# A change to a kernel

A Trainium2 kernel in Tile. Each change is traced through the code before it is run; then its result is given, and at the end why.

## The inputs

From the reference program:

~~~python
D_MODEL = 1024
BATCH = 1
SEQ = 256
DEPTH = 1
DEC_BATCH = 1
DEC_SEQ = 1024
PAST_LEN = 128
RET_HEADS = 4
RET_DK = 256
RET_DV = 256
RET_QK_W = RET_HEADS * RET_DK
RET_V_W = RET_HEADS * RET_DV
RET_CHUNK = 128
ROPE_BASE = 10000.0
POOL_WINDOWS = (2, 4, 8, 16)
POOL_GROUPS = 4
POOL_GW = 256
POOL_W = POOL_GROUPS * POOL_GW
MEM_TOKENS = 256
MEM_HEADS = 4
MEM_HD = 256
MEM_W = MEM_HEADS * MEM_HD
N_BRANCH = 3
D_FF = 2816
CONV_W = 3
EPS = 1e-6
IN_SPLITS = (RET_QK_W, 2 * RET_QK_W, 2 * RET_QK_W + RET_V_W, 2 * RET_QK_W + 2 * RET_V_W,
             2 * RET_QK_W + 2 * RET_V_W + POOL_W, 2 * RET_QK_W + 2 * RET_V_W + POOL_W + MEM_W)
IN_COLS = 2 * RET_QK_W + 2 * RET_V_W + POOL_W + MEM_W + N_BRANCH * D_MODEL
kernel_name = "hybrid_retention_pool_memory_encoder"
_drawn_inputs = setup_inputs
def setup_inputs(seed: int = 0) -> dict:
    key = jax.random.key(seed)
    ks = jax.random.split(key, 26)
    f32 = jnp.float32
    def nrm(k, shape, scale):
        return jax.random.normal(k, shape, f32) * scale
    def gain(k, shape):
        return 1.0 + 0.05 * jax.random.normal(k, shape, f32)
    decay_base = jnp.log(2.0 ** (5.0 + jnp.arange(RET_HEADS, dtype=f32)) - 1.0)
    L = DEPTH
    return {
        "x_prompt": nrm(ks[0], (BATCH, SEQ, D_MODEL), 1.0),
        "x_sample": nrm(ks[1], (DEC_BATCH, DEC_SEQ, D_MODEL), 1.0),
        "mem_prompt": nrm(ks[2], (BATCH, MEM_TOKENS, D_MODEL), 1.0),
        "mem_sample": nrm(ks[3], (DEC_BATCH, MEM_TOKENS, D_MODEL), 1.0),
        "g_mix_pre": gain(ks[4], (L, D_MODEL)),
        "g_mix_post": gain(ks[5], (L, D_MODEL)),
        "g_mem": gain(ks[6], (L, D_MODEL)),
        "w_in": nrm(ks[7], (L, D_MODEL, IN_COLS), D_MODEL ** -0.5),
        "decay_fwd": decay_base[None, :] + 0.1 * jax.random.normal(ks[8], (L, RET_HEADS), f32),
        "decay_bwd": decay_base[None, :] + 0.1 * jax.random.normal(ks[9], (L, RET_HEADS), f32),
        "ret_gn": gain(ks[10], (L, RET_V_W)),
        "w_ret_out": nrm(ks[11], (L, RET_V_W, D_MODEL), RET_V_W ** -0.5),
        "pool_w": nrm(ks[12], (L, POOL_GROUPS, POOL_GW, POOL_GW), POOL_GW ** -0.5),
        "pool_scale": gain(ks[13], (L, POOL_W)),
        "w_pool_out": nrm(ks[14], (L, POOL_W, D_MODEL), POOL_W ** -0.5),
        "w_mem_kv": nrm(ks[15], (L, D_MODEL, 2 * MEM_W), D_MODEL ** -0.5),
        "w_mem_out": nrm(ks[16], (L, MEM_W, D_MODEL), MEM_W ** -0.5),
        "w_o": nrm(ks[17], (L, D_MODEL, D_MODEL), D_MODEL ** -0.5),
        "g_ffn_pre": gain(ks[18], (L, D_MODEL)),
        "g_ffn_post": gain(ks[19], (L, D_MODEL)),
        "w_up": nrm(ks[20], (L, D_MODEL, 2 * D_FF), D_MODEL ** -0.5),
        "conv_w": nrm(ks[21], (L, CONV_W, 2 * D_FF), CONV_W ** -0.5),
        "conv_b": nrm(ks[22], (L, 2 * D_FF), 0.02),
        "w_down": nrm(ks[23], (L, D_FF, D_MODEL), D_FF ** -0.5),
    }
def setup_inputs(seed=0):
    import zlib
    import numpy as np
    out = dict(_drawn_inputs(seed))
    spreads = {}
    factors = {'g_mem': 8.0, 'conv_b': 3.553, 'ret_gn': 8.0, 'pool_scale': 8.0}
    for name, (base, spread) in spreads.items():
        noise = np.random.default_rng([zlib.crc32(name.encode()), seed]).standard_normal(out[name].shape)
        drawn = base * np.exp(spread * noise) if base else spread * noise
        out[name] = __import__('jax').numpy.asarray(drawn.astype(out[name].dtype))
    for name, factor in factors.items():
        out[name] = (out[name] * factor).astype(out[name].dtype)
    return out
~~~

## The kernel

This version passes the check below. Parts that the changes do not touch are left out, as marked.

~~~python
from contextlib import ExitStack
import concourse.bass as bass
import concourse.tile as tile
from concourse import mybir
from concourse._compat import with_exitstack
from concourse.masks import make_identity
F32 = mybir.dt.float32
F32R = mybir.dt.float32r
I32 = mybir.dt.int32
AF = mybir.ActivationFunctionType
ALU = mybir.AluOpType
AX = mybir.AxisListType
PSUM = bass.MemoryType.PSUM
DRAM = bass.MemoryType.DRAM
P = 128
D = 1024
TP = 256
TS = 1024
T = TP + TS
KC = D // P
NT = T // P
H = 4
HD = 256
MEM = 256
TM = 2 * MEM
C = 256
NCH = T // C
DFF = 2816
NF = DFF // P
# ... lines 30 to 35 stand in the diff
SLOT = 2 * T
PK = {}
_o = 0
for _n, _w in (("g_mix_pre", KC), ("g_mem", KC), ("g_ffn_pre", KC), ("ret_gn", KC), ("pool_scale", KC),
               ("conv_w", 2 * NF * 3), ("conv_b", 2 * NF), ("decay_fwd", H), ("decay_bwd", H)):
    PK[_n] = (_o, _w)
    _o += _w
PK_W = _o
# ... lines 44 to 50 left out
class Weights:
    RAW, RING = 2, 4
    def __init__(self, nc, pool, srcs):
        self.nc, self.pool, self.srcs = nc, pool, srcs
        self.raw, self.hl = {}, {}
        self.n_load = self.n_split = self.n_taken = self.n_done = 0
        self.limit = self.load_limit = len(srcs)
    def load(self):
        if self.n_load < self.load_limit and self.n_load < self.n_split + self.RAW:
            t = self.pool.tile([P, 1024], F32, tag="wr", name="wr", bufs=self.RAW)
            self.nc.sync.dma_start(out=t, in_=self.srcs[self.n_load])
            self.raw[self.n_load] = t
            self.n_load += 1
    def split(self):
        if not self.can_split():
            return
        if self.n_split >= self.n_load:
            self.load()
        h = self.pool.tile([P, 1024], F32R, tag="wh", name="wh", bufs=self.RING)
        l = self.pool.tile([P, 1024], F32R, tag="wl", name="wl", bufs=self.RING)
        self.split_to(h[:], l[:])
        self.hl[self.n_split - 1] = (h, l)
    def split_to(self, h, l):
        r = self.raw.pop(self.n_split)
        self.nc.scalar.activation(h, r[:], AF.Copy)
        self.nc.vector.tensor_tensor(out=l, in0=r[:], in1=h.bitcast(F32), op=ALU.subtract)
        self.n_split += 1
        self.load()
    def tick(self):
        self.load()
        self.split()
    def take(self, n=1):
        self.n_done = self.n_taken
        while self.n_split < self.n_taken + n:
            self.split()
        out = [self.hl.pop(self.n_taken + i) for i in range(n)]
        self.n_taken += n
        while self.n_split < self.n_taken + 2 and self.can_split():
            self.split()
        return out
    def can_split(self):
        return self.n_split < min(self.limit, self.load_limit, self.n_done + self.RING)
@with_exitstack
def encoder(ctx: ExitStack, tc: tile.TileContext, a: dict):
    nc = tc.nc
    const = ctx.enter_context(tc.tile_pool(name="const", bufs=1))
    dram = ctx.enter_context(tc.tile_pool(name="scratch", bufs=1, space=DRAM))
    tiny = ctx.enter_context(tc.tile_pool(name="tiny", bufs=1))
    wpool = ctx.enter_context(tc.tile_pool(name="w", bufs=1, side="right"))
    big = ctx.enter_context(tc.tile_pool(name="big", bufs=1))
    ctx.enter_context(tc.manual_schedule())
    slots = {"n": 0, "bx": None}
    def slot(shape, dt=F32R):
        n = slots["n"]
        slots["n"] += 1
        pool, tag, bufs = (big, "b", 8) if n % 10 < 8 else (slots["bx"], "bx", 2)
# ... lines 107 to 112 left out
        if len(shape) > 1:
            v = v.rearrange(f"p ({' '.join(names)}) -> p {' '.join(names)}",
                            **{k: s for k, s in zip(names[1:], shape[1:])})
        return v
    def hilo(src, hi, lo, scale=None):
        if scale is None:
            nc.scalar.activation(hi, src, AF.Copy)
            nc.vector.tensor_tensor(out=lo, in0=src, in1=hi.bitcast(F32), op=ALU.subtract)
        else:
            nc.scalar.activation(hi, src, AF.Copy, scale=scale)
            nc.vector.scalar_tensor_tensor(out=lo, in0=src, scalar=scale, in1=hi.bitcast(F32),
                                           op0=ALU.mult, op1=ALU.subtract)
# ... lines 125 to 128 left out
    def rsqrt(pool, v, n, mul):
# ... lines 130 to 132 left out
        nc.vector.tensor_scalar(out=x, in0=v, scalar1=mul, scalar2=EPS, op0=ALU.mult, op1=ALU.add)
        nc.vector.tensor_scalar(out=y[:].bitcast(I32), in0=x[:].bitcast(I32), scalar1=1, scalar2=None,
                                op0=ALU.logical_shift_right)
        nc.vector.tensor_scalar(out=y[:].bitcast(I32), in0=y[:].bitcast(I32), scalar1=-1.0,
                                scalar2=float(0x5F3759DF), op0=ALU.mult, op1=ALU.add)
        for _ in range(3):
            nc.vector.tensor_tensor(out=t, in0=y[:], in1=y[:], op=ALU.mult)
            nc.vector.scalar_tensor_tensor(out=t, in0=t[:], scalar=-0.5, in1=x[:], op0=ALU.mult, op1=ALU.mult)
            nc.vector.scalar_tensor_tensor(out=y, in0=t[:], scalar=1.5, in1=y[:], op0=ALU.add, op1=ALU.mult)
        return y
    def rsqrt_act(pool, v, between=None):
# ... lines 144 to 152 left out
        nc.vector.scalar_tensor_tensor(out=y, in0=t[:], scalar=1.5, in1=y[:], op0=ALU.add, op1=ALU.mult)
        return y
    w_in = a["w_in"]
    srcs = [a["w_kv"][i] for i in range(16)]
# ... lines 157 to 178 left out
    for _ in range(2):
        srcs += [a["w_down"][i] for i in range(NF)]
    ws = Weights(nc, wpool, srcs)
    wo_at = up_at - KC
    ws.limit = wo_at
# ... lines 184 to 190 left out
    def col(name, i=0, n=1):
        o, _ = PK[name]
        return pk[:, o + i:o + i + n]
# ... lines 194 to 203 left out
    om_d = [dram.tile([P, 2, T], F32, name=f"omd{h}") for h in range(H)]
# ... lines 205 to 208 left out
    h2_d = dram.tile([P, KC, T], F32, name="h2d")
    fg_d = [dram.tile([P, T], F32, name=f"fgd{i}") for i in range(NF)]
    bg = []
    def sums():
        lag = 2
        def stage(i, q):
            u, v = (a["w_up"][n].rearrange("p (a b) -> p a b", b=512) for n in (q, NF + q))
            both = lambda x: x.unsqueeze(1).to_broadcast([P, 2, 512])
            s12, s34 = s12_d[q], s34_d[q]
# ... lines 218 to 235 left out
    def tick(step=True):
# ... lines 237 to 261 left out
    def mmb(*shape):
        return bank(ps_mm, shape, "mm", "mm")
# ... lines 264 to 286 left out
    def load_x(src, n=D, eng=nc.gpsimd):
# ... lines 288 to 303 left out
    def x_stats():
# ... lines 305 to 314 left out
        xrs = rsqrt(s0, xss[:], NT, 1.0 / D)
        for c in range(4):
            rs[c] = load_x(a["xT"][:, c, :], T)
        yield
        yield
        xrb = s0.tile([P, T], F32, name="xrb")
        for o, n in GROUPS:
# ... lines 322 to 326 left out
        def scale(c):
            if c < KC:
                nc.vector.tensor_tensor(out=rs[c], in0=rs[c][:], in1=xrb[:], op=ALU.mult)
        scale(0)
        for c in range(KC):
            scale(c + 1)
            r = rs.pop(c)
            s = slot([2, T])
            hilo(r[:], s[:, 0, :], s[:, 1, :], col("g_mix_pre", c))
            hT.append(s)
            if c + 4 < KC:
                rs[c + 4] = load_x(a["xT"][:, c + 4, :], T)
# ... lines 339 to 345 left out
    def decay_tables():
        d = col("decay_fwd", 0, 2 * H)
# ... lines 348 to 351 left out
        nc.vector.tensor_scalar(out=s, in0=u[:], scalar1=2.0, scalar2=None, op0=ALU.add)
# ... lines 353 to 355 left out
        nc.vector.tensor_scalar(out=r, in0=s2[:], scalar1=2.0 / 19, scalar2=2.0 / 17, op0=ALU.mult, op1=ALU.add)
        for k in range(7, -1, -1):
            nc.vector.tensor_tensor(out=r, in0=r[:], in1=s2[:], op=ALU.mult)
            nc.vector.tensor_scalar(out=r, in0=r[:], scalar1=2.0 / (2 * k + 1), scalar2=None, op0=ALU.add)
# ... lines 360 to 363 left out
        nc.scalar.activation(cdec, lg[:], AF.Exp, scale=float(C))
        for h in range(H):
            for dr in range(2):
                sc = lg[:, dr * H + h:dr * H + h + 1]
                nc.scalar.activation(qdec[:, dr, h, :], kcol("cmi" if dr else "ip1"), AF.Exp, scale=sc)
                nc.scalar.activation(kdec[:, dr, h, :], kcol("j" if dr else "cm1j"), AF.Exp, scale=sc)
# ... lines 370 to 374 left out
        for h in range(H):
            dt = dtab[:, h].rearrange("p a b -> p (a b)")
            nc.vector.tensor_scalar(out=dt, in0=rel[:, 0, :], scalar1=lg[:, h:h + 1], scalar2=None, op0=ALU.mult)
            nc.vector.scalar_tensor_tensor(out=dt, in0=rel[:, 1, :], scalar=lg[:, H + h:H + h + 1], in1=dt,
                                           op0=ALU.mult, op1=ALU.add)
# ... lines 380 to 383 left out
    bg.append(mem_stats())
    bg.append(x_stats())
    bg.append(decay_tables())
    with tc.tile_pool(name="st0", bufs=3) as stp:
        done = []
        for m in range(8):
            (wh, wl), = ws.take()
            b = (chb if m % 2 else mmb)(TM)
            for c in range(KC):
                mm3(b, wh[:, c * P:(c + 1) * P], wl[:, c * P:(c + 1) * P], memT[c][:, 0, :], memT[c][:, 1, :],
                    c == 0, c == KC - 1)
            done.append((m, b))
# ... lines 396 to 408 left out
        for h in range(H):
            w2 = ws.take(2)
            for j in range(2):
                b = mmb(2, HD)
                for i in range(2):
                    ts = slice((2 * j + i) * P, (2 * j + i + 1) * P)
                    for c in range(KC):
                        wh, wl = (w[:, (c % 4) * HD:(c % 4 + 1) * HD] for w in w2[c // 4])
                        mm3(b[:, i, :], memT[c][:, 0, ts], memT[c][:, 1, ts], wh, wl, c == 0, c == KC - 1)
                o = stp.tile([P, TM], F32, tag="st", name="st")
                for i in range(2):
                    nc.scalar.activation(o[:, i * HD:(i + 1) * HD], b[:, i, :], AF.Copy,
                                         scale=mrs[:, 2 * j + i:2 * j + i + 1])
                nc.gpsimd.dma_start(out=vm_d[h][:, 2 * j:2 * j + 2, :],
                                    in_=o[:].rearrange("p (a b) -> p a b", b=HD))
                tick()
    drain()
    p0.close()
    def fm_groups(wh, wl, src, groups=GROUPS):
        for o, n in groups:
            b = mmb(n)
            for c in range(KC):
# ... lines 431 to 443 stand in the diff
    mq_done = set()
    def mem_chain():
        jobs = [(h, j) for h in range(H) for j in range(NCH)]
        kraw, vraw, khl, vhl, qs, pr, pt = {}, {}, {}, {}, {}, {}, {}
        def load_k(h):
            kraw[h] = mp.tile([P, 2, TM], F32, tag="kraw", name="kraw")
            nc.sync.dma_start(out=kraw[h], in_=km_d[h][:])
# ... lines 451 to 453 left out
        def split_k(h):
            t = khl[h] = mp.tile([P, 2, 2, TM], F32R, tag="khl", name="khl")
            hilo(kraw.pop(h)[:], t[:, 0], t[:, 1])
            if h + 1 < H:
                load_k(h + 1)
        def split_v(h):
            t = vhl[h] = mp.tile([P, 2, 4, HD], F32R, tag="vhl", name="vhl")
            hilo(vraw.pop(h)[:], t[:, 0], t[:, 1])
            if h + 1 < H:
                load_v(h + 1)
        def split_q(n):
            h, j = jobs[n]
            t = qs[n] = mp.tile([P, 2, 2, C], F32R, tag="qhl", name="qhl", bufs=2)
            hilo(mq[h][:, :, j * C:(j + 1) * C], t[:, 0], t[:, 1])
        def scores(n):
            h, j = jobs[n]
            q, k, mo = qs.pop(n), khl[h], (MEM if j else 0)
            b = chb(2, MEM)
            for i in range(2):
                for d in range(2):
                    ts = slice(i * P, (i + 1) * P)
# ... lines 475 to 482 left out
            for i in range(2):
                nc.scalar.activation(e[:, i, :], b[:, i, :], AF.Exp, scale=HD ** -0.5, bias=mx[:, i:i + 1],
# ... lines 485 to 489 left out
        def transp(n):
            e = pr.pop(n)
# ... lines 492 to 496 left out
            hilo(b, t[:, 0], t[:, 1])
        def pv(n):
            h, j = jobs[n]
            t, v, mo = pt.pop(n), vhl[h], (2 if j else 0)
            b = chb(2, C)
            for d in range(2):
                ds = slice(d * P, (d + 1) * P)
# ... lines 504 to 507 left out
            nc.scalar.activation(o, b, AF.Copy)
            nc.gpsimd.dma_start(out=om_d[h][:, :, j * C:(j + 1) * C], in_=o[:])
        load_k(0)
        load_v(0)
        for _ in range(4):
# ... lines 513 to 515 left out
        while 0 not in mq:
# ... lines 517 to 521 left out
        while t < n + 2:
# ... lines 523 to 529 left out
            if t < n:
                scores(t)
                if t + 1 < n:
# ... lines 533 to 535 left out
                    while h not in mq:
                        yield
                    split_q(t + 1)
                    if j == NCH - 1:
                        mq_done.add(h)
            t += 1
            yield
    bg.append(mem_chain())
    summing[0] = sums()
    for h in range(H):
        while h >= 2 and h - 2 not in mq_done:
            tick()
        t = mp.tile([P, 2, T], F32, tag="mq", name="mq", bufs=2)
        for e in range(2):
            (wh, wl), = ws.take()
            for o, n, b in fm_groups(wh, wl, hT):
                nc.vector.tensor_copy(t[:, e, o:o + n], b)
                if e == 1 and o == GROUPS[-1][0]:
                    mq[h] = t
                tick()
    for h in range(H):
        w2 = ws.take(2)
        for j in range(NCH):
            b = mmb(2, HD)
            for i in range(2):
                ts = slice((2 * j + i) * P, (2 * j + i + 1) * P)
                for c in range(KC):
                    wh, wl = (w[:, (c % 4) * HD:(c % 4 + 1) * HD] for w in w2[c // 4])
# ... lines 564 to 575 left out
    def pool_chain():
        pieces = ((PAD, 0, TP), (PAD + TP + PAD, TP, TS))
        for g, w in enumerate(WINDOWS):
# ... lines 579 to 584 left out
            for c in range(2):
# ... lines 586 to 588 left out
                cur, lo, hi = x, PAD - 8, PW - PAD + 7
                step = 1
                while step < w:
# ... lines 592 to 596 left out
                    else:
                        k = step // 2
                        lo, hi = lo + k, hi - k
# ... lines 600 to 640 left out
        (wh, wl), = ws.take()
# ... lines 642 to 655 left out
        for (o, n, b1), (_, _, b2) in zip(fm_groups(*w2[0], hT), fm_groups(*w2[1], hT)):
# ... lines 657 to 675 left out
    def state_chain(sp):
# ... lines 677 to 679 left out
        def load(n):
            if n < len(jobs):
                h, c = jobs[n]
                kr[n] = sp.tile([P, 2, C], F32, tag="k1", name="k1", bufs=2)
                vr[n] = sp.tile([P, 2, HD], F32, tag="v1", name="v1", bufs=2)
                nc.sync.dma_start(out=kr[n], in_=k_d[h][:, c])
                nc.sync.dma_start(out=vr[n], in_=v_d[h][:, c])
# ... lines 687 to 701 left out
        def product(n):
            h, c = jobs[n]
            k, (drs, v) = kt.pop(n), vt.pop(n)
            lo, hi = drs[0], drs[-1] + 1
            bs = [chb(hi - lo, HD) for _ in range(2)]
            for d in range(2):
                ds = slice(d * P, (d + 1) * P)
                for i in range(2):
                    mm3(bs[d], k[:, 0, i, ds], k[:, 1, i, ds], v[:, 0, i, lo:hi, :], v[:, 1, i, lo:hi, :],
                        i == 0, i == 1)
            for dr in drs:
                cd = cdec[:, dr * H + h:dr * H + h + 1]
                s = sp.tile([P, 2, HD], F32, tag=f"sb{c}" if dr else "sf", name="s", bufs=1 if dr else 2)
                for d in range(2):
                    b = bs[d][:, dr - lo, :]
                    if dr or c == 1:
                        nc.scalar.activation(s[:, d, :], b, AF.Copy)
                    else:
                        nc.vector.scalar_tensor_tensor(out=s[:, d, :], in0=sf[h][:, d, :], scalar=cd, in1=b,
                                                       op0=ALU.mult, op1=ALU.add)
                if dr == 0:
                    sf[h] = s
                    nc.gpsimd.dma_start(out=st_d[h][:, c - 1], in_=s[:])
                else:
                    sb[c] = s
                    if c == NCH - 1:
                        nc.gpsimd.dma_start(out=st_d[h][:, 5], in_=s[:])
                        for c2 in (NCH - 2, NCH - 3):
                            nc.vector.scalar_tensor_tensor(out=sb[c2], in0=sb[c2 + 1][:], scalar=cd, in1=sb[c2][:],
                                                           op0=ALU.mult, op1=ALU.add)
                            nc.gpsimd.dma_start(out=st_d[h][:, 3 + c2 - 2], in_=sb[c2][:])
        load(0)
        load(1)
        for _ in range(4):
# ... lines 736 to 743 left out
    with tc.tile_pool(name="rgp", bufs=1) as rp:
# ... lines 745 to 756 left out
    def ret_chain(rp):
# ... lines 758 to 761 left out
        def load(n):
            if n >= len(jobs):
                return
            h, c = jobs[n]
            r = raw[n] = {}
            for nm, src in (("q", q_d[h][:, c]), ("k", k_d[h][:, c]), ("v", v_d[h][:, c])):
                r[nm] = rp.tile([P, 2, C], F32, tag=f"{nm}r", name="qkvr")
                nc.sync.dma_start(out=r[nm], in_=src)
            r["g"] = rp.tile([P, 2, C], F32, tag="gr", name="gr", bufs=3)
            nc.sync.dma_start(out=r["g"], in_=g_d[h][:, :, c * C:(c + 1) * C])
# ... lines 772 to 779 left out
        def split(n):
# ... lines 781 to 783 left out
            for nm in ("k", "q", "v"):
                q[nm] = rp.tile([P, 2, 2, C], F32R, tag=f"{nm}hl", name="qkvhl", bufs=1 if nm == "k" else 2)
                hilo(raw[n][nm][:], q[nm][:, 0], q[nm][:, 1])
        def scores(n):
# ... lines 788 to 790 left out
            for j in range(2):
                js = slice(j * P, (j + 1) * P)
# ... lines 793 to 797 left out
            hilo(s[:], t[:, 0], t[:, 1])
            if sides(c):
                u = sts[n] = rp.tile([P, 2, 2, 2, HD], F32R, tag="shl", name="shl")
                for dr in sides(c):
                    hilo(raw[n][dr][:], u[:, 0, :, dr, :], u[:, 1, :, dr, :])
        def output(n):
            h, c = jobs[n]
            q, v, t = qkv[n]["q"], qkv[n]["v"], st.pop(n)
            bi = chb(2, HD)
            for i in range(2):
                ts = slice(i * P, (i + 1) * P)
# ... lines 809 to 811 left out
            src = bi
            drs = sides(c)
            if drs:
                s = sts.pop(n)
                lo, hi = drs[0], drs[-1] + 1
                nc.scalar.activation(y, bi, AF.Copy)
                src = y
                for i in range(2):
                    ts = slice(i * P, (i + 1) * P)
                    b = chb(hi - lo, HD)
                    for d in range(2):
                        mm3(b, q[:, 0, d, ts], q[:, 1, d, ts], s[:, 0, d, lo:hi, :], s[:, 1, d, lo:hi, :],
                            d == 0, d == 1)
                    for dr in drs:
                        nc.vector.scalar_tensor_tensor(out=y[:, i, :], in0=b[:, dr - lo, :],
                                                       scalar=qdec[:, dr, h, i:i + 1], in1=y[:, i, :],
                                                       op0=ALU.mult, op1=ALU.add)
            bs = tiny.tile([P, 2, 6], F32, tag="bs", name="bs")
            ag = tiny.tile([P, 2, 2], F32, tag="ag", name="ag")
            for i in range(2):
                nc.vector.bn_stats(out=bs[:, i, :], in_=src[:, i, :])
                nc.vector.bn_aggr(out=ag[:, i, :], in_=bs[:, i, :])
            rs = rsqrt(tiny, ag[:, :, 1], 2, 1.0)
            for i in range(2):
                nc.vector.tensor_scalar(out=y[:, i, :], in0=src[:, i, :], scalar1=ag[:, i, 0:1],
                                        scalar2=rs[:, i:i + 1], op0=ALU.subtract, op1=ALU.mult)
        def transp(n):
            h, c = jobs[n]
            y = yn.pop(n)
# ... lines 841 to 845 left out
            nc.vector.tensor_tensor(out=o, in0=b, in1=raw.pop(n)["g"][:], op=ALU.mult)
            nc.gpsimd.dma_start(out=yr_d[h][:, :, c * C:(c + 1) * C], in_=o[:])
        load(0)
# ... lines 849 to 852 left out
        load(1)
        yield
        for n in range(len(jobs)):
# ... lines 856 to 862 left out
            load(n + 2)
# ... lines 864 to 866 left out
    def gate_unit(m, pool, step):
        (wh, wl), = ws.take()
        for o, n, b in fm_groups(wh, wl, hT):
            gate_out(m, pool, o, n, b)
            tick(step and (n == 512 or m == 0))
# ... lines 872 to 875 left out
    rs_ = ExitStack()
    rp = rs_.enter_context(tc.tile_pool(name="rtp", bufs=1))
    bg.append(ret_chain(rp))
    m = 0
    while bg:
        gate_unit(m, rp, True)
        m += 1
    rs_.close()
    ds.close()
    rights = ExitStack()
    slots["bx"] = rights.enter_context(tc.tile_pool(name="bx", bufs=1, side="right"))
    lp = rights.enter_context(tc.tile_pool(name="lhs", bufs=1, side="right"))
# ... lines 888 to 894 stand in the diff
        if n == 512:
            return op.tile([P, 512], F32, tag="h2s", name="h2s", bufs=2)
        return op.tile([P, 256], F32, tag="gate256", name="gate256")
    def load_branch(src, cs):
        out = []
        for c in cs:
            s = slot([2, T])
            for o in (0, T // 2):
                r = xtile()
                nc.sync.dma_start(out=r[:, 0:T // 2], in_=src[c // 2][:, c % 2, o:o + T // 2])
                hilo(r[:, 0:T // 2], s[:, 0, o:o + T // 2], s[:, 1, o:o + T // 2])
            out.append(s)
        return out
    def load_wo(n):
        out = []
        while ws.n_split < wo_at:
            ws.split()
        for _ in range(n):
            s = slot([2, D])
            if ws.n_split >= ws.n_load:
                ws.load()
            ws.split_to(s[:, 0, :], s[:, 1, :])
            out.append(s)
        return out
    def gain(src):
        t = op.tile([P, D], F32, tag="gpost", name="gpost")
        nc.sync.dma_start(out=t, in_=src.to_broadcast([P, D]))
        return t
    branches = ((2, om_d), (1, yp_d), (0, yr_d))
    for _ in summing[0]:
        pass
# ... lines 926 to 932 stand in the diff
    (wh, wl), = ws.take()
# ... lines 934 to 940 stand in the diff
        ws.tick()
    zs.close()
    ps_f = ctx.enter_context(tc.tile_pool(name="ps_f", bufs=2, space=PSUM))
    turn = [0]
    def role(r):
        return ps_f.tile([P, 512], F32, tag=r, name="f", bufs=2)
    def fbank():
        turn[0] += 1
        return role("abde"[turn[0] % 4])
    def mmb(n):
# ... lines 951 to 960 stand in the diff
        return gt
    for bi, (br, _) in enumerate(branches):
        bT = nxt
# ... lines 964 to 971 stand in the diff
                    else:
                        wo += load_wo(KC - 4)
                        late = list(zip(groups, gts))
                        groups = ()
                for (o, n, b), gt in zip(groups, gts):
# ... lines 977 to 986 stand in the diff
                if br:
                    nxt = load_branch(branches[bi + 1][1], range(2))
                else:
# ... lines 990 to 995 stand in the diff
    def finish(t, bs, x, bank):
        u = xtile()
        v = xtile()
        ss = tiny.tile([P, 3], F32, tag="ss", name="ss", bufs=2)
        for i in range(2):
            nc.vector.tensor_tensor(out=u[:, i * 512:(i + 1) * 512], in0=bs[i], in1=gpost[:, i * 512:(i + 1) * 512],
                                    op=ALU.mult)
            nc.scalar.activation(bs[i], bs[i], AF.Square, scale=D ** -0.5, accum_out=ss[:, i:i + 1])
        yield
        nc.vector.scalar_tensor_tensor(out=ss[:, 0:1], in0=ss[:, 0:1], scalar=EPS, in1=ss[:, 1:2],
                                       op0=ALU.add, op1=ALU.add)
        rs = rsqrt_act(tiny, ss[:, 0:1])
        yield
        nc.vector.scalar_tensor_tensor(out=x, in0=u[:], scalar=rs[:, 0:1], in1=x[:], op0=ALU.mult, op1=ALU.add)
        nc.gpsimd.dma_start(out=x2_d[t][:], in_=x[:])
        yield
        nc.scalar.activation(v, x[:], AF.Square, scale=D ** -0.5, accum_out=ss[:, 2:3])
        yield
        nc.vector.tensor_scalar(out=ss[:, 2:3], in0=ss[:, 2:3], scalar1=EPS, scalar2=None, op0=ALU.add)
        r2 = rsqrt_act(tiny, ss[:, 2:3])
        yield
        nc.vector.tensor_scalar(out=v, in0=x[:], scalar1=r2[:, 0:1], scalar2=None, op0=ALU.mult)
        yield
        yield
        for hf in range(2):
            b = bank().rearrange("p (a b) -> p a b", b=P)
# ... lines 1022 to 1027 stand in the diff
            nc.gpsimd.dma_start(out=h2_d[:, 4 * hf:4 * hf + 4, t * P:(t + 1) * P], in_=s[:])
            yield
    LA = 3
    tiles = list(range(TP // P, NT)) + list(range(TP // P))
    order = [(t, c) for t in tiles for c in range(KC)]
    lh = {}
    def acc_split(n):
# ... lines 1035 to 1041 stand in the diff
                next(g)
            except StopIteration:
                bg.remove(g)
    def late_merge(i):
        (o, n, b), gt = late[i]
        merge(0, KC - 1, o, n, b, gt)
    hmap = {}
    for nm, cs in (("B11", range(4)), ("B21", range(4)), ("T2", range(4)), ("T1", range(4)), ("T3", range(4)),
                   ("B22", range(4)), ("T4", range(4))):
# ... lines 1051 to 1053 left out
    def hterm(nm, c, w):
        i = hmap[nm, c, w]
        if i >= 40:
            return hslots[8][:, i - 40, :]
        return hslots[i // 5][:, (i % 5) * HS:(i % 5 + 1) * HS]
    def put(nm, c, src):
        hilo(src, hterm(nm, c, 0), hterm(nm, c, 1))
    early = {}
    def early_load(k):
        r = wpool.tile([P, 1024], F32, tag="wr", name="wr", bufs=Weights.RAW)
        early[k] = r[:].rearrange("p (a b) -> p a b", b=HS)
# ... lines 1065 to 1078 stand in the diff
        if sign > 0:
            nc.vector.tensor_tensor(out=o, in0=x, in1=y, op=ALU.subtract)
        else:
            nc.vector.scalar_tensor_tensor(out=o, in0=x, scalar=-1.0, in1=y, op0=ALU.mult, op1=ALU.subtract)
    late_merge(0)
    for n in range(LA):
        acc_split(n)
    for n, (t, c) in enumerate(order):
        i_t = n // KC
        if c == 0:
            bs = [fbank()[:] for _ in range(2)]
        acc_split(n + LA)
        l = lh.pop(n)
        for i in range(2):
            cs = slice(i * 512, (i + 1) * 512)
            mm3(bs[i], l[:, 0, :], l[:, 1, :], wo[c][:, 0, cs], wo[c][:, 1, cs], c == 0, c == KC - 1)
        step()
        if c == KC - 2:
            x = xtile()
            nc.sync.dma_start(out=x, in_=a["x"][t])
        if i_t == 0:
            if c in (0, 1):
                late_merge(c + 1)
            elif c in (2, 3):
                wo += load_wo(1)
            elif c == 4:
                ws.limit = len(srcs)
                ws.n_taken = ws.n_done = ws.n_split
# ... lines 1107 to 1158 stand in the diff
        nc.vector.scalar_tensor_tensor(out=z[:, 1:n], in0=src[:, 0:n - 1], scalar=col("conv_w", i),
                                       in1=z[:, 1:n], op0=ALU.mult, op1=ALU.add)
        yield
        nc.vector.scalar_tensor_tensor(out=z[:, 0:n - 1], in0=src[:, 1:n], scalar=col("conv_w", i + 2),
                                       in1=z[:, 0:n - 1], op0=ALU.mult, op1=ALU.add)
    def centre(z, src, u, m):
        nc.scalar.activation(z, src, AF.Identity, scale=col("conv_w", 3 * (u * NF + m) + 1),
                             bias=col("conv_b", u * NF + m))
    where = {nm: up_at + i for i, nm in enumerate(stream)}
    def unit(nm, q, k):
        h, l = ws.hl[where[nm, q]]
        cs = slice(k * 512, (k + 1) * 512)
        return h[:, cs], l[:, cs]
    def release(nm, q):
        ws.hl.pop(where[nm, q])
        ws.n_taken += 1
        ws.n_done += 1
    def product(b, w, nm, first, last, cs=range(4)):
        for c in cs:
            ks = slice(c * P, (c + 1) * P)
            for k, (x, y) in enumerate(((0, 0), (0, 1), (1, 0))):
                nc.tensor.matmul(b, w[x][:, ks], hterm(nm, c, y), start=first and c == k == 0,
                                 stop=last and c == 3 and k == 2, skip_group_check=True)
    def prompt(b, w, half):
        for c in range(4):
            ks = slice(c * P, (c + 1) * P)
            k = 4 * half + c
            mm3(b, w[0][:, ks], w[1][:, ks], h2p[:, k, 0, :], h2p[:, k, 1, :], k == 0, k == KC - 1)
    def snap(o, b):
        nc.scalar.activation(o, b, AF.Copy)
        return o
    def add(o, x, y):
        nc.vector.tensor_tensor(out=o, in0=x, in1=y, op=ALU.add)
    def minus(o, x, y):
        nc.vector.scalar_tensor_tensor(out=o, in0=x, scalar=-1.0, in1=y, op0=ALU.mult, op1=ALU.subtract)
    def half_tile():
# ... lines 1195 to 1205 stand in the diff
            d["e1"] = role("e")[:, 0:TP]
        prompt(d["e1"], unit("u0", q, half), half)
    def pr1_out(q):
        d = Q[q]
        z = d["pg"] = up.tile([P, TP], F32, tag="pg", name="pg", bufs=2)
        e = d.pop("e1")
        centre(z, e, 0, q)
        for _ in taps(z, e, TP, 3 * q):
            pass
        nc.scalar.activation(z, z[:], AF.Gelu_apprx_tanh)
    def c11(q):
        d = Q[q]
        d["ug"] = ugtile()
        add(d["ug"][:, LO], d.pop("b"), d.pop("s1"))
    def p2(q):
        d = Q[q]
        d["b"] = role("b")[:]
        product(d["b"], unit("u0", q, 1), "B21", True, True)
        c11(q)
        release("u0", q)
        ws.split()
    def pr2(q, half):
        d = Q[q]
        if half == 0:
            d["e2"] = role("e")[:, 0:TP]
        prompt(d["e2"], unit("a2", q, half), half)
    def pr2_out(q):
        d = Q[q]
        z = up.tile([P, TP], F32, tag="pv", name="pv", bufs=2)
        e = d.pop("e2")
        centre(z, e, 1, q)
        for _ in taps(z, e, TP, 3 * (NF + q)):
            pass
        g = d.pop("pg")
        nc.vector.tensor_tensor(out=g, in0=g[:], in1=z[:], op=ALU.mult)
        nc.gpsimd.dma_start(out=fg_d[q][:, 0:TP], in_=g[:])
    def conv_u(q):
        d = Q[q]
        d["zg"] = xtile()
        centre(d["zg"], d["ug"][:], 0, q)
        yield from taps(d["zg"], d["ug"], TS, 3 * q)
        nc.scalar.activation(d["zg"], d["zg"][:], AF.Gelu_apprx_tanh)
    def conv_v(q):
        d = Q[q]
        zv = op.tile([P, TS], F32, tag="gpost", name="zv")
        centre(zv, d["uv"][:], 1, q)
        yield
        yield from taps(zv, d["uv"], TS, 3 * (NF + q))
# ... lines 1254 to 1256 left out
        nc.gpsimd.dma_start(out=fg_d[q][:, TP:T], in_=zg[:])
        d.clear()
    def p4(q):
        d = Q[q]
        product(d["d"], unit("a2", q, 1), "T4", False, True)
        minus(d["uv"][:, LO], d["d"], d["u2"])
    gsl, first_g = {}, []
    halves = (0, 640)
    def g_load(hb, k):
        n = min(4, NF - 4 * k)
        t = big.tile([P, SLOT], F32, tag="b", name="b", bufs=8)
        for i in range(n):
# ... lines 1269 to 1313 stand in the diff
    add(u4, x5, d0["u2"])
    ws.split()
    pr1(1, 0)
    pr1(1, 1)
    d0["uv"] = xtile()
    minus(d0["uv"][:, HI], d0["d"], u4)
    c11(0)
    release("u0", 1)
    ws.split()
    release("s12", 0)
    ws.split()
    product(x5, unit("s34", 0, 1), "B22", False, True)
    add(d0["ug"][:, HI], x5, d0["u2"])
    release("s34", 0)
    ws.split()
    pr1_out(0)
    pr2(0, 0)
# ... lines 1331 to 1336 stand in the diff
    for _ in cu:
        pass
# ... lines 1339 to 1345 stand in the diff
        d, more = Q[q], q + 1 < NF
        product(d["a"], unit("s12", q, 1), "T2", False, True)
        d["u2"] = snap(half_tile(), d["a"])
        next(cv)
        pr2(q, 0)
        next(cv, None)
        d["d"] = role("d")[:]
        product(d["d"], unit("s34", q, 0), "T3", True, True)
        if not more:
            for k in range(2):
                g = pair[:, k * 1280:(k + 1) * 1280].rearrange("p (a b) -> p a b", b=640)
                hilo(gsl[0, k], g[:, 0, :], g[:, 1, :])
                first_g.append(g)
        product(d["a"], unit("s12", q, 0), "T1", False, True)
        u4 = snap(half_tile(), d["a"])
        release("s12", q)
        ws.split()
        pr2(q, 1)
        d["uv"] = xtile()
        minus(d["uv"][:, HI], d["d"], u4)
        pr2_out(q)
        if more:
            p1(q + 1)
        if q + 2 == NF:
            g_load(0, 0)
        product(d["a"], unit("s34", q, 1), "B22", False, True)
        snap(d["ug"][:, HI], d["a"])
        release("s34", q)
# ... lines 1374 to 1376 left out
        if more:
            pr1(q + 1, 0)
# ... lines 1379 to 1384 left out
        if more:
            pr1(q + 1, 1)
# ... lines 1387 to 1392 left out
    for _ in cv:
        pass
    ups.close()
    hcs.close()
    fp = ctx.enter_context(tc.tile_pool(name="ffn", bufs=1, reuse_waits="tile"))
    gpost2 = []
    def last_half(i, hf, b, res, ss):
        j = op.tile([P, 512], F32, tag="h2s", name="junk", bufs=2)
        nc.scalar.activation(j, b, AF.Square, scale=D ** -0.5, accum_out=ss[:, hf, i:i + 1])
    def last_gain(i, hf, b, res):
        cs = slice(hf * 512, (hf + 1) * 512)
        nc.vector.tensor_tensor(out=res[i][:, cs], in0=b, in1=gpost2[0][:, cs], op=ALU.mult)
    def close_tile(t, res, rs, x):
        for h in range(2):
            cs = slice(h * 512, (h + 1) * 512)
            nc.vector.scalar_tensor_tensor(out=res[:, cs], in0=res[:, cs], scalar=rs, in1=x[:, cs],
                                           op0=ALU.mult, op1=ALU.add)
            (nc.sync if h == 0 else nc.scalar if t == NT - 1 else nc.gpsimd).dma_start(out=a["out"][t][:, cs], in_=res[:, cs])
    def load_x2(t):
        x = xtile()
        nc.sync.dma_start(out=x, in_=x2_d[t][:])
        return x
    def close_first(res, ss):
        yield
        nc.vector.tensor_tensor(out=ss[:, 0, :], in0=ss[:, 0, :], in1=ss[:, 1, :], op=ALU.add)
# ... lines 1418 to 1420 left out
        for i in range(5):
            if i < 4:
                xs[i + 1] = load_x2(i + 1)
            close_tile(i, res[i], rs[:, i:i + 1], xs.pop(i))
# ... lines 1425 to 1427 left out
    for hb in range(2):
        gls = {}
        last = 2 * NF - (8 if hb else 0)
        def g_split(n):
# ... lines 1432 to 1440 left out
            hilo(gsl[hb, n % NF], g[:, 0, :], g[:, 1, :])
            gls[n] = g
        if hb == 0:
            gls.update(enumerate(first_g))
# ... lines 1445 to 1447 left out
        if hb == 0:
            gpost2.append(gain(a["g_ffn_post"]))
        ss = fp.tile([P, P], F32, tag="fss", name="fss", bufs=2)[:, 0:10].rearrange("p (a b) -> p a b", b=5)
        res = [fp.tile([P, D], F32, tag=f"res{i}", name="res") for i in range(5)]
        bs = [fbank()[:] for _ in range(5)]
        held = []
        def partial(i, n, w):
            k, gl = n % NF, gls[n]
            ts = slice(i * P, (i + 1) * P)
            cs = slice((k % 2) * 512, (k % 2 + 1) * 512)
            mm3(bs[i], gl[:, 0, ts], gl[:, 1, ts], w[0][:, cs], w[1][:, cs], k == 0, k == NF - 1)
        for n in range(2 * NF):
            if n == NF:
                for i in range(5):
                    last_half(i, 0, bs[i], res, ss)
                    last_gain(i, 0, bs[i], res)
                bs = [fbank()[:] for _ in range(5)]
# ... lines 1465 to 1508 left out
def _prepare(i, np):
# ... lines 1510 to 1521 left out
    up = _unit_fm(i["w_up"][0], np)
# ... lines 1523 to 1573 left out
~~~

## The check

Each version is built for the chip and then run in the instruction-level simulator with its race detector on. The run must end, and the outputs must be finite and agree with the reference within bounds. A version can fail by a data race, a semaphore race, a deadlock, NaN or inf, wrong values, a read of memory that it has not written, or a refusal by the build. The simulator fills memory that was never written with NaN and refuses most reads of bytes that still belong to an earlier tile. Tile gives a tile its slot at its first write; tiles of one tag take their slots in the order in which the code first writes them, while other ready work may be reordered; a deadlock over slots is found when the kernel is built.

## Change 1, to the kernel above

~~~diff
--- before.py
+++ after.py
@@ -30,6 +30,7 @@
 EPS = 1e-6
 WINDOWS = (2, 4, 8, 16)
 GROUPS = ((0, 512), (512, 512), (1024, 256))
+MERGED = ((TP, 512), (TP + 512, 512), (0, TP))
 PAD = 16
 PW = PAD + TP + PAD + TS + PAD
 PCOLS = PW - 2 * PAD
@@ -431,13 +432,13 @@
                 cs = slice(c * P, (c + 1) * P)
                 mm3(b, wh[:, cs], wl[:, cs], src[c][:, 0, o:o + n], src[c][:, 1, o:o + n], c == 0, c == KC - 1)
             yield o, n, b
-    def fm_kouter(wh, wl, src):
-        bs = [mmb(n) for _, n in GROUPS]
+    def fm_kouter(wh, wl, src, groups=GROUPS):
+        bs = [mmb(n) for _, n in groups]
         for c in range(KC):
             cs = slice(c * P, (c + 1) * P)
-            for (o, n), b in zip(GROUPS, bs):
+            for (o, n), b in zip(groups, bs):
                 mm3(b, wh[:, cs], wl[:, cs], src[c][:, 0, o:o + n], src[c][:, 1, o:o + n], c == 0, c == KC - 1)
-        return [(o, n, b) for (o, n), b in zip(GROUPS, bs)]
+        return [(o, n, b) for (o, n), b in zip(groups, bs)]
     pa = ExitStack()
     mp = pa.enter_context(tc.tile_pool(name="memp", bufs=1))
     mq = {}
@@ -888,7 +889,10 @@
     op = ctx.enter_context(tc.tile_pool(name="outp", bufs=1))
     accs = ExitStack()
     accp = accs.enter_context(tc.tile_pool(name="acc", bufs=1))
-    acc = [accp.tile([P, T], F32, name=f"acc{i}") for i in range(KC)]
+    acc_s = [accp.tile([P, TS], F32, name=f"acc{i}") for i in range(KC)]
+    acc_p = rights.enter_context(tc.tile_pool(name="accp", bufs=1, side="right")).tile([P, KC, TP], F32, name="accp")
+    def acc(c, o, n):
+        return acc_p[:, c, o:o + n] if o < TP else acc_s[c][:, o - TP:o - TP + n]
     def xtile():
         return op.tile([P, D], F32, tag="x", name="x", bufs=3)
     def stile(n):
@@ -926,7 +930,8 @@
     summing[0] = None
     nxt = load_branch(om_d, range(2))
     for c in range(2, KC):
-        nc.sync.dma_start(out=acc[c], in_=om_d[c // 2][:, c % 2, :])
+        for o, n in ((0, TP), (TP, TS)):
+            nc.sync.dma_start(out=acc(c, o, n), in_=om_d[c // 2][:, c % 2, o:o + n])
     while m < 23:
         gate_unit(m, None, False)
         m += 1
@@ -934,7 +939,8 @@
     groups = fm_kouter(wh, wl, hT)
     for c in range(2, KC):
         s = slot([2, T])
-        hilo(acc[c][:], s[:, 0, :], s[:, 1, :])
+        for o, n in ((0, TP), (TP, TS)):
+            hilo(acc(c, o, n), s[:, 0, o:o + n], s[:, 1, o:o + n])
         nxt.append(s)
     for o, n, b in groups:
         gate_out(23, None, o, n, b)
@@ -951,10 +957,10 @@
         return fbank()[:, 0:n]
     def merge(br, m, o, n, b, gt):
         if br == 2:
-            nc.vector.tensor_tensor(out=acc[m][:, o:o + n], in0=b, in1=gt[:, 0:n], op=ALU.mult)
+            nc.vector.tensor_tensor(out=acc(m, o, n), in0=b, in1=gt[:, 0:n], op=ALU.mult)
         else:
             nc.vector.tensor_tensor(out=gt[:, 0:n], in0=b, in1=gt[:, 0:n], op=ALU.mult)
-            nc.vector.tensor_tensor(out=acc[m][:, o:o + n], in0=acc[m][:, o:o + n], in1=gt[:, 0:n], op=ALU.add)
+            nc.vector.tensor_tensor(out=acc(m, o, n), in0=acc(m, o, n), in1=gt[:, 0:n], op=ALU.add)
     def load_gate(br, m, o, n):
         gt = stile(n)
         nc.sync.dma_start(out=gt[:, 0:n], in_=gate_d[br * 8 + m][:, o:o + n])
@@ -964,8 +970,8 @@
         for m in range(KC):
             (wh, wl), = ws.take()
             if m in (0, KC - 1):
-                gts = [load_gate(br, m, o, n) for o, n in GROUPS]
-                groups = fm_kouter(wh, wl, bT)
+                gts = [load_gate(br, m, o, n) for o, n in MERGED]
+                groups = fm_kouter(wh, wl, bT, MERGED)
                 if m:
                     if br:
                         nxt += load_branch(branches[bi + 1][1], range(2, KC))
@@ -977,10 +983,10 @@
                     merge(br, m, o, n, b, gt)
                     ws.tick()
             else:
-                gts = [load_gate(br, m, *GROUPS[0]), None, load_gate(br, m, *GROUPS[2])]
-                for i, (o, n, b) in enumerate(fm_groups(wh, wl, bT)):
+                gts = [load_gate(br, m, *MERGED[0]), None, load_gate(br, m, *MERGED[2])]
+                for i, (o, n, b) in enumerate(fm_groups(wh, wl, bT, MERGED)):
                     if i == 0:
-                        gts[1] = load_gate(br, m, *GROUPS[1])
+                        gts[1] = load_gate(br, m, *MERGED[1])
                     merge(br, m, o, n, b, gts[i])
                     ws.tick()
             if m == KC - 3:
@@ -990,6 +996,7 @@
                     wo = load_wo(2)
                     gpost = gain(a["g_mix_post"])
     HS = TS // 2
+    raws = []
     def big_tile(dt=F32R):
         return big.tile([P, SLOT], dt, tag="b", name="b", bufs=8)
     hslots = [big_tile() for _ in range(2)]
@@ -1022,6 +1029,13 @@
             for i in range(4):
                 c = 4 * hf + i
                 nc.tensor.transpose(b[:, i, :], v[:, c * P:(c + 1) * P], ident[:])
+            if t >= NT - 2:
+                o = t * P - TP
+                for i in range(4):
+                    c = 4 * hf + i
+                    nc.scalar.activation(raws[0][:, c, o:o + P], b[:, i, :], AF.Copy, scale=col("g_ffn_pre", c))
+                yield
+                continue
             s = op.tile([P, 4, P], F32, tag="h2s", name="h2s", bufs=2)
             for i in range(4):
                 nc.scalar.activation(s[:, i, :], b[:, i, :], AF.Copy, scale=col("g_ffn_pre", 4 * hf + i))
@@ -1035,7 +1049,7 @@
         if n < len(order):
             t, c = order[n]
             l = lh[n] = lp.tile([P, 2, P], F32R, tag="lh", name="lh", bufs=LA + 1)
-            hilo(acc[c][:, t * P:(t + 1) * P], l[:, 0, :], l[:, 1, :])
+            hilo(acc(c, t * P, P), l[:, 0, :], l[:, 1, :])
     def step():
         for g in list(bg):
             try:
@@ -1065,14 +1079,11 @@
         nc.sync.dma_start(out=early[k], in_=h2_d[:, 2 * k:2 * k + 2, TP:TP + HS])
     ups = ExitStack()
     up = None
-    h2r = {}
-    def h2_load(k, alloc):
-        r = h2r[k] = alloc()
-        if k < KC:
-            nc.sync.dma_start(out=r, in_=h2_d[:, k, TP:T])
-        else:
-            o = 4 * (k - KC)
-            nc.sync.dma_start(out=r[:].rearrange("p (a b) -> p a b", b=TP), in_=h2_d[:, o:o + 4, 0:TP])
+    trs = ExitStack()
+    def h2_prompt_load(k):
+        r = xtile()
+        nc.sync.dma_start(out=r[:].rearrange("p (a b) -> p a b", b=TP), in_=h2_d[:, 4 * k:4 * k + 4, 0:TP])
+        return r
     def ugtile():
         return up.tile([P, TS], F32, tag="ug", name="ug", bufs=2)
     def mix(o, x, y, sign=1.0):
@@ -1107,52 +1118,44 @@
                 ws.load_limit = ws.n_split + 4
         if i_t in (1, 2, 3, 4) and c == 2:
             ws.tick()
-        if (i_t, c) in ((5, 4), (5, 5), (7, 0), (7, 1)):
+        if (i_t, c) in ((5, 4), (5, 5)):
             early_load(len(early))
         if i_t == 6 and c % 2 == 0:
             put("B11", c // 2, early[c // 4][:, (c // 2) % 2, :])
+        k1, k2 = slice(0, 4), slice(4, 8)
+        if i_t == NT - 2 and c in (3, 5) or i_t == NT - 1 and c in (1, 2):
+            o = 0 if i_t == NT - 2 else 256
+            r1, r2, r4 = (raws[0][:, k, x + o:x + o + 256] for k, x in ((k1, 0), (k1, HS), (k2, HS)))
+            if c in (3, 1):
+                mix(r1, r1, r2)
+            else:
+                mix(r2, r4, r2)
         if i_t == NT - 1:
-            if 1 <= c <= 4:
-                put("B21", c - 1, early[2 + (c - 1) // 2][:, (c - 1) % 2, :])
             if c in (0, 1, 2, 3, 6, 7):
                 hslots.append(big_tile())
-            if c == 6:
-                mix(h2r[0][:, 0:HS], h2r[0][:, 0:HS], h2r[0][:, HS:])
-            if c == 7:
-                put("T1", 0, h2r[0][:, 0:HS])
+            if c in (3, 4):
+                for k in (0, 1) if c == 3 else (2, 3):
+                    put("B21", k, raws[0][:, 4 + k, 0:HS])
+            if c >= 5:
+                for k in ((0,), (1, 2), (3,))[c - 5]:
+                    put("T1", k, raws[0][:, k, 0:HS])
+            if c == 4:
+                ws.load_limit = len(srcs)
+                ws.load()
         if c == KC - 1:
             bg.append(finish(t, bs, x, (lambda: role("e")[:]) if i_t >= NT - 2 else (lambda: fbank()[:])))
-        if (i_t, c) == (NT - 1, KC - LA - 1):
+        if (i_t, c) == (NT - 3, KC - LA - 1):
             accs.close()
-            up = ups.enter_context(tc.tile_pool(name="up", bufs=1, reuse_waits="tile"))
-            h2p = up.tile([P, KC, 2, TP], F32R, name="h2p")
-            h2_load(0, ugtile)
-            h2_load(4, ugtile)
-            ws.load_limit = len(srcs)
-            ws.load()
+            raws.append(trs.enter_context(tc.tile_pool(name="raws", bufs=1, reuse_waits="tile")).tile(
+                [P, KC, TS], F32, name="raws"))
+            for k in range(KC):
+                nc.sync.dma_start(out=raws[0][:, k, 0:768], in_=h2_d[:, k, TP:TP + 768])
     rights.close()
     hcs = ExitStack()
     hc = hcs.enter_context(tc.tile_pool(name="hc", bufs=1, side="right", reuse_waits="tile"))
     hslots.append(hc.tile([P, 16, HS], F32R, name="hc"))
-    def terms(c):
-        lo, hi = slice(0, HS), slice(HS, TS)
-        r1, r2 = h2r.pop(c), h2r.pop(c + 4)
-        if c:
-            mix(r1[:, lo], r1[:, lo], r1[:, hi])
-            put("T1", c, r1[:, lo])
-            yield
-        mix(r1[:, hi], r2[:, hi], r1[:, hi])
-        put("B22", c, r2[:, hi])
-        yield
-        mix(r2[:, hi], r1[:, lo], r2[:, hi], -1.0)
-        put("T3", c, r1[:, hi])
-        yield
-        put("T2", c, r2[:, hi])
-        mix(r2[:, lo], r2[:, hi], r2[:, lo], -1.0)
-        yield
-        put("T4", c, r2[:, lo])
-    def prompt_terms(k):
-        r = h2r.pop(KC + k)[:].rearrange("p (a b) -> p a b", b=TP)
+    def prompt_terms(k, r):
+        r = r[:].rearrange("p (a b) -> p a b", b=TP)
         cs = slice(4 * k, 4 * k + 4)
         hilo(r, h2p[:, cs, 0, :], h2p[:, cs, 1, :])
     def taps(z, src, n, i):
@@ -1195,11 +1198,11 @@
         return op.tile([P, HS], F32, tag="h2s", name="u2", bufs=2)[:]
     Q = [{} for _ in range(NF)]
     LO, HI = slice(0, HS), slice(HS, TS)
-    def p1(q):
+    def p1(q, s1=None):
         d = Q[q]
         d["a"] = role("a")[:]
         product(d["a"], unit("u0", q, 0), "B11", True, True)
-        d["s1"] = snap(up.tile([P, HS], F32, tag="s1", name="s1", bufs=2)[:], d["a"])
+        d["s1"] = snap(up.tile([P, HS], F32, tag="s1", name="s1", bufs=2)[:] if s1 is None else s1, d["a"])
     def pr1(q, half):
         d = Q[q]
         if half == 0:
@@ -1269,45 +1272,50 @@
             v = t[:, i * 640:(i + 1) * 640]
             nc.sync.dma_start(out=v, in_=fg_d[4 * k + i][:, halves[hb]:halves[hb] + 640])
             gsl[hb, 4 * k + i] = v
-    def gptile():
-        return op.tile([P, TS], F32, tag="gpost", name="hr")
     step()
-    h2_load(1, gptile)
-    p1(0)
-    p1(1)
-    for _ in terms(0):
-        step()
-    step()
-    h2_load(5, xtile)
-    h2_load(2, xtile)
+    R = raws[0]
+    s1s = op.tile([P, TS], F32, tag="gpost", name="s1s")
+    p1(0, s1s[:, LO])
+    p1(1, s1s[:, HI])
     d0, d1 = Q[0], Q[1]
     d0["b"], d1["b"] = role("b")[:], role("b")[:]
     d0["d"], x5 = role("d")[:], role("d")[:]
-    for c in range(4):
-        one = range(c, c + 1)
-        product(d0["b"], unit("u0", 0, 1), "B21", c == 0, c == 3, one)
-        product(d1["b"], unit("u0", 1, 1), "B21", c == 0, c == 3, one)
-        product(d0["a"], unit("s12", 0, 1), "T2", False, c == 3, one)
-        product(x5, unit("s12", 0, 0), "T1", c == 0, c == 3, one)
-        product(d0["d"], unit("s34", 0, 0), "T3", c == 0, c == 3, one)
-        if c == 3:
-            break
-        while bg:
+    put("T3", 0, R[:, 0, HI])
+    put("T3", 1, R[:, 1, HI])
+    step()
+    put("T3", 2, R[:, 2, HI])
+    put("T3", 3, R[:, 3, HI])
+    step()
+    put("B22", 0, R[:, 4, HI])
+    put("B22", 1, R[:, 5, HI])
+    step()
+    put("B22", 2, R[:, 6, HI])
+    put("B22", 3, R[:, 7, HI])
+    step()
+    for k in range(4):
+        mix(R[:, 4 + k, HI], R[:, k, LO], R[:, 4 + k, HI], -1.0)
+        put("T2", k, R[:, 4 + k, HI])
+        if k == 1:
             step()
-        if c == 0:
-            h2_load(6, xtile)
-        for _ in terms(c + 1):
-            pass
-        if c == 0:
-            h2_load(KC, ugtile)
-            h2_load(KC + 1, ugtile)
-            h2_load(3, gptile)
-            h2_load(7, xtile)
-        elif c == 1:
-            for k in range(2):
-                prompt_terms(k)
-            pr1(0, 0)
-            pr1(0, 1)
+    step()
+    product(d0["b"], unit("u0", 0, 1), "B21", True, True)
+    product(d1["b"], unit("u0", 1, 1), "B21", True, True)
+    product(x5, unit("s12", 0, 0), "T1", True, True)
+    product(d0["d"], unit("s34", 0, 0), "T3", True, True)
+    while bg:
+        step()
+    product(d0["a"], unit("s12", 0, 1), "T2", False, True)
+    hr = [h2_prompt_load(k) for k in range(2)]
+    mix(R[:, 4:8, LO], R[:, 4:8, HI], R[:, 4:8, LO], -1.0)
+    for k in range(4):
+        put("T4", k, R[:, 4 + k, LO])
+    trs.close()
+    up = ups.enter_context(tc.tile_pool(name="up", bufs=1, reuse_waits="tile"))
+    h2p = up.tile([P, KC, 2, TP], F32R, name="h2p")
+    for k in range(2):
+        prompt_terms(k, hr[k])
+    pr1(0, 0)
+    pr1(0, 1)
     release("u0", 0)
     d0["u2"] = snap(half_tile(), d0["a"])
     u4 = half_tile()
@@ -1331,6 +1339,7 @@
     pr2(0, 1)
     cu = conv_u(0)
     next(cu)
+    c11(1)
     p4(0)
     release("a2", 0)
     ws.split()
@@ -1339,7 +1348,6 @@
     cv = conv_v(0)
     next(cv)
     pr2_out(0)
-    c11(1)
     pr1_out(1)
     next(cv)
     for q in range(1, NF):
~~~

### Trace

1. Hunks in order.
 - `MERGED` lists (256,512), (768,512), (0,256); `fm_kouter` takes `groups`.
 - `acc` becomes a function over eight `acc_s` tiles [P,1024] (left) and one `acc_p` [P,8,256] (right, in `rights`); the `om_d` staging and its `hilo` go in two pieces.
 - `merge`, `load_gate` and the branch loop use `MERGED`.
 - `finish` writes tiles t>=8 into `raws[0]`, not `h2_d`.
 - `h2r`, `h2_load` and `terms` go; `h2_prompt_load` comes.
 - The loop opens `raws` at (7,4), mixes in it, and puts B21 and T1 from it.
 - After the loop: `s1s` under tag `gpost`, puts from `R`, products over all c, then `trs.close()` and `up`. `c11(1)` moves up.

2. Does `MERGED` cover the columns and split legally? 256..768, 768..1280 and 0..256 make 1280. In `acc(c,o,n)`, o=256 and o=768 give `acc_s` 0:512 and 512:1024; o=0, n=256 gives all of `acc_p[:,c]`. No piece straddles TP. The sizes stay 512, 512, 256 in that order, so `mmb(n)` takes the same banks and `stile(n)` the same `h2s`/`gate256` tiles. `load_gate` reads the same o,n that `merge` uses.

3. Late merges. `late` now holds c=7 in order 256.., 768.., 0... The first tile is t=2, columns 256..384, inside late group 0. `acc_split(7)`, the first to read `acc` for c=7, is called at n=4; `late_merge(0)` is before the loop, 1 and 2 at n=0 and n=1. Tile 0 is split from n=61 on. All merges precede.

4. Does `accs.close()` at (7,4) drop data still needed? n=60, and `acc_split(63)` ran at the top of that trip: t=9, c=7, the last sample split. At n=61 `acc_split(64)` is t=0, o=0, which goes to `acc_p`, alive until `rights.close()`. The last is `acc_split(79)` at n=76.

5. Space. `acc` was 8×5120 = 40960 bytes; now 32768 left and 8192 right. `raws` is 8×1024×4 = 32768, the size just freed. `hc` is 16×512×4 = 32768; `rights` gives back bx 2×10240, `lh` 4×1024 and `acc_p` 8192 = 32768. `up` lists h2p 16384, ug 8192, s1 4096, pg 2048, pv 2048 = 32768, which fits where `raws` was. Each stage matches its predecessor to the byte.

6. Are all `raws` bytes written before being read? The DMAs at n=60 take `h2_d` columns TP..TP+768, tiles 2..7. `finish` for t=7 is appended at n=47; its ninth step, n=56, issues the second half-store. The DRAM dependency orders the load after that store. Tile 8 is appended at n=55: its eighth step is n=63, ninth n=64, after `raws.append` at n=60. It writes 768:896. Tile 9 runs n=71 and n=72, writing 896:1024. Tiles 0 and 1 still go to `h2_d`.

7. Mixes. At n=67 `r1` = [0:4, 0:256] minus [0:4, 512:768]; at n=69 `r2` = r4 − r2. Both lie within loaded columns. At i_t=9, c=1 is n=73, one after the last tile 9 write; it uses 256:512 and 768:1024. The `A and B or C and D` condition groups as needed, and c=3 or 1 picks r1 first, so r2 is used before its overwrite. Operands are fp32 SBUF tiles on all 128 partitions, so both inputs start in one quadrant, the safe case by the Trainium skill's Vector engine page.

8. Values against the removed `terms`. T1 = r1lo−r1hi, T3 = r2hi−r1hi, same. B22 puts R[4..7,HI] before the T2 mix overwrites it. T2 = −T1−r2hi, T4 = −T2−r2lo, with the same sign branch. B21 was put from unmixed R[4+k,LO] at c=3,4, well before T4 alters it.

9. Slots of `hslots`. Lines 1051-1053 are left out; read in list order, eight entries a name, B21 is 8..15 and T1 24..31. At c=3 there are six tiles: B21 needs slots 1..3. T1 at c=5 needs 4 and 5; at c=7 entries 30,31 need slot 6, of eight present. First writes run in slot order 2,3,4,5,6, then 7 by T3. By the `slot` count the freed tiles are wo[0..5], each read for the last time at its own c of i_t=9, before these writes.

10. Weight staging. `early_load` now runs twice, for B11 only, read in i_t=6. `ws.load()` stays at (9,4). Fewer `wr` tiles are queued, in unchanged order, so no slot cycle appears.

11. `s1s`. Tag `gpost` has one buffer. Its former holder is read in the first segment of `finish`; the `step()` before `s1s` runs that for t=1. `s1s` is read by `c11(0)` and by `c11(1)`, which now stands ahead of `next(cv)`, the first write of `zv`. Had `c11(1)` stayed put, the tag would have locked; the move closes it. `ug` has two buffers for q=0 and 1.

12. PSUM. `d0["a"]` is snapped in `p1`, then T2 accumulates with first=False; x5 takes T1 with start, later B22. `product` starts at c=k=0 once. The transposes go to role e, another bank from a, b, d.

13. Prompt. `while bg` finishes t=1's `h2_d` stores before `h2_prompt_load`; x-tag order x,u,v,hr0,hr1,uv has every reader emitted. T4 puts precede `trs.close()`, and `up` carries `reuse_waits="tile"`, which leaves h2p's wait for the raws readers in place.

14. Nothing failed. The riskiest access is `raws` over the closed `acc_s`; `acc_split(63)` before `accs.close()` and the wait for the users of its own bytes, which the pool's `reuse_waits="tile"` leaves in place, close it. Forecast: a pass.

Verdict before the run: it passes the check (chance of passing: 84 in 100).

### Result

The version passed the check.

## Why change 1 passed

A near version deadlocked:

~~~text
DeadlockException: Deadlock detected!
Tile f_16533 (needed by I-16534, InstMatmult from kernel.py::127) is waiting for a slot of tag 'e' of pool 'ps_f' (bufs=2); all of that tag's slots are held by f_16388, f_16453.
Tile wr_16633 (needed by I-16634, InstDMACopy from kernel.py::62) is waiting for a slot of tag 'wr' (without tag= or offset=, a tile's tag is its name) of pool 'w' (bufs=2); all of that tag's slots are held by wr_16498, wr_16579.
Tile zv_16502 (needed by I-16503, InstActivation from kernel.py::1168) is waiting for a slot of tag 'gpost' of pool 'outp' (bufs=1); all of that tag's slots are held by s1s_16166.
[cut]
~~~

From that version to this one:

~~~diff
--- before.py
+++ after.py
@@ -1340,4 +1340,5 @@
     cu = conv_u(0)
     next(cu)
+    c11(1)
     p4(0)
     release("a2", 0)
@@ -1348,5 +1349,4 @@
     next(cv)
     pr2_out(0)
-    c11(1)
     pr1_out(1)
     next(cv)
~~~

The tightest new place is the single `gpost` buffer. `s1s` takes it; `c11(0)` and `c11(1)` read its halves through `d.pop("s1")`, and the next tile of the tag is `zv`, first written by `centre(zv, ...)` at the first `next(cv)`. The slot frees only after the last `s1s` reader, so `c11(1)` must be able to run without anything queued behind `zv`. The passing version puts it after the first `next(cu)`, ahead of `cv = conv_v(0)`.

The near version puts it after `pr2_out(0)`. The message then shows `zv_16502` waiting for tag `gpost`, held by `s1s_16166`. Likely cycle: the ScalarE `centre` of `pr2_out(0)` queues behind `zv`'s `centre`; the VectorE `taps` wait for it; `c11(1)`, the reader that would free `s1s`, queues behind those `taps`. The `e` and `wr` waits are likely consequences: `pr1_out(1)`, which reads `e1` of q=1, also comes later.

The rule is the message's: a tile waits while live tiles hold all its tag's slots. The instruction order comes from the code. The other large reuse, `raws` over the closed `acc_s`, follows `acc_split(63)`, the last sample split.

The trace in hindsight. The forecast was right. Step 11 decided it: it named `s1s`, its two readers and the one buffer, and said "Had `c11(1)` stayed put, the tag would have locked", which the near run confirms, though it did not walk the engine queues. The recounts hold: n=60 for (7,4), `finish` segments 8 and 9 at n=71 and n=72 for tile 9, and 32768 bytes for each of `raws`, `up` and `hc`. Step 9 rested on the left-out `hmap` lines, and steps 13 and 14 on an inferred meaning of `reuse_waits="tile"`. The pass settles for the simulator the doubts over `raws` reuse and the `wr` order; neither is shown for the chip (not run).

To carry over. When a new tile borrows a one-buffer tag, check that its last reader is issued before the tag's next first write, and that no engine queue places that reader behind work waiting for the write.
